# A change to a kernel

A Trainium2 kernel in Tile for eight cores. Each change is traced through the code before it is run; then its result is given, and at the end why.

## The inputs

From the reference program:

~~~python
D_MODEL = 1024
BATCH = 1
SEQ = 512
DEPTH = 1
DEC_BATCH = 1
DEC_SEQ = 256
PAST_LEN = 128
D_MIX = D_MODEL
D_ATT = D_MIX // 2
D_CONV = D_MIX - D_ATT
ATT_HEAD_DIM = 64
N_ATT_HEADS = D_ATT // (2 * ATT_HEAD_DIM)
N_MAPS = 2 * N_ATT_HEADS
V_HEAD_DIM = 2 * ATT_HEAD_DIM
CONV_WIDTH = 3
D_IN = 3 * D_ATT + 3 * D_CONV
Q_BLOCK = 128
NUM_BUCKETS = 32
MAX_DISTANCE = 128
N_GROUPS = 4
EXPERTS_PER_GROUP = 4
N_EXPERTS = N_GROUPS * EXPERTS_PER_GROUP
TOP_K_IN_GROUP = 2
D_EXPERT = 256
PLE_DIM = 256
EPS = 1e-6
kernel_name = "hymba_diffattn_shortconv_hmoe_encoder"
_drawn_inputs = setup_float32
def setup_float32(seed: int = 0) -> dict:
    key = jax.random.key(0)
    ks = jax.random.split(key, 26)
    f32 = jnp.float32
    nrm = lambda k, shape, s: jax.random.normal(k, shape, f32) * s
    gain = lambda k, shape: 1.0 + 0.02 * jax.random.normal(k, shape, f32)
    return {
        "x_prompt": nrm(ks[0], (BATCH, SEQ, D_MODEL), 1.0),
        "x_sample": nrm(ks[1], (DEC_BATCH, DEC_SEQ, D_MODEL), 1.0),
        "p_prompt": nrm(ks[2], (DEPTH, BATCH, SEQ, PLE_DIM), 1.0),
        "p_sample": nrm(ks[3], (DEPTH, DEC_BATCH, DEC_SEQ, PLE_DIM), 1.0),
        "norm_mix": gain(ks[4], (DEPTH, D_MODEL)),
        "w_in": nrm(ks[5], (DEPTH, D_MODEL, D_IN), D_MODEL ** -0.5),
        "q_norm": gain(ks[6], (DEPTH, ATT_HEAD_DIM)),
        "k_norm": gain(ks[7], (DEPTH, ATT_HEAD_DIM)),
        "lambda_q1": nrm(ks[8], (DEPTH, ATT_HEAD_DIM), 0.1),
        "lambda_k1": nrm(ks[9], (DEPTH, ATT_HEAD_DIM), 0.1),
        "lambda_q2": nrm(ks[10], (DEPTH, ATT_HEAD_DIM), 0.1),
        "lambda_k2": nrm(ks[11], (DEPTH, ATT_HEAD_DIM), 0.1),
        "attn_sub_norm": gain(ks[12], (DEPTH, V_HEAD_DIM)),
        "conv_w": nrm(ks[13], (DEPTH, CONV_WIDTH, D_CONV), CONV_WIDTH ** -0.5),
        "w_out": nrm(ks[14], (DEPTH, D_MIX, D_MODEL), D_MIX ** -0.5),
        "rel_bias": nrm(ks[15], (NUM_BUCKETS, N_MAPS), 0.1),
        "norm_ffn": gain(ks[16], (DEPTH, D_MODEL)),
        "w_group": nrm(ks[17], (DEPTH, D_MODEL, N_GROUPS), D_MODEL ** -0.5),
        "b_group": nrm(ks[18], (DEPTH, N_GROUPS), 0.01),
        "w_erouter": nrm(ks[19], (DEPTH, D_MODEL, N_EXPERTS), D_MODEL ** -0.5),
        "b_erouter": nrm(ks[20], (DEPTH, N_EXPERTS), 0.01),
        "w_gate_up": nrm(ks[21], (DEPTH, N_EXPERTS, D_MODEL, 2 * D_EXPERT), D_MODEL ** -0.5),
        "w_down": nrm(ks[22], (DEPTH, N_EXPERTS, D_EXPERT, D_MODEL), D_EXPERT ** -0.5),
        "w_ple_proj": nrm(ks[23], (DEPTH, PLE_DIM, D_MODEL), PLE_DIM ** -0.5),
        "w_ple_gate": nrm(ks[24], (DEPTH, D_MODEL, D_MODEL), D_MODEL ** -0.5),
        "ple_norm": gain(ks[25], (DEPTH, D_MODEL)),
    }
def setup_float32(seed=0):
    import zlib
    import numpy as np
    out = dict(_drawn_inputs(seed))
    spreads = {}
    factors = {'q_norm': 3.594,
     'k_norm': 2.901,
     'lambda_k1': 8.0,
     'lambda_q2': 8.0,
     'attn_sub_norm': 4.706,
     'norm_ffn': 2.847,
     'b_group': 6.245,
     'b_erouter': 5.25,
     'ple_norm': 7.369}
    for name, (base, spread) in spreads.items():
        noise = np.random.default_rng([zlib.crc32(name.encode()), seed]).standard_normal(out[name].shape)
        drawn = base * np.exp(spread * noise) if base else spread * noise
        out[name] = __import__('jax').numpy.asarray(drawn.astype(out[name].dtype))
    for name, factor in factors.items():
        out[name] = (out[name] * factor).astype(out[name].dtype)
    return out
def setup_inputs():
    return {k: jnp.asarray(v).astype(jnp.bfloat16) for k, v in setup_float32(0).items()}
~~~

## The kernel

This version passes the check below. Parts that the changes do not touch are left out, as marked.

~~~python
import numpy as np
import ml_dtypes
from concourse import mybir, bass
from concourse.libnrt import get_dma_mask_from_physical, logical_to_physical_core_id, PhysicalAddress
from concourse.kernels.custom_comms.operand import DstId, remote_transfer
F32 = mybir.dt.float32
BF = mybir.dt.bfloat16
FR = mybir.dt.float32r
I32 = mybir.dt.int32
ALU = mybir.AluOpType
ACT = mybir.ActivationFunctionType
AX = mybir.AxisListType
GROUP = [list(range(8))]
# ... lines 14 to 35 left out
def _consts():
    ident = np.eye(128)
    anti = np.eye(128)[::-1]
    blk = np.kron(np.eye(2), np.ones((64, 64))) / 64.0
    full = np.ones((128, 128)) / 128.0
    tri = np.triu(np.ones((128, 128)), 1)
    ones = np.ones((128, 128))
    iota1 = np.tile(np.arange(1, 129)[None, :], (128, 1))
    return np.concatenate([ident, anti, blk, full, tri, ones, iota1], axis=1).astype(ml_dtypes.bfloat16)
def p2p(tc, cc, sem, plan, post=None):
    for arm in tc.SwitchCoreId([mybir.EngineType.Pool], n=128):
        me = arm.logical % 8
        base = arm.logical - me
        ps = arm.pa.phys
        jobs = []
        for dr, dst, src, ne in plan(me):
            pd = logical_to_physical_core_id(base + dr, arm.node_id_4, trn_type="TRN2")
            jobs.append((get_dma_mask_from_physical(ps, pd), pd, dst, src, ne))
        jobs.sort(key=lambda j: bin(j[0]).count("1"))
        narrow = 0xFFFF
        for j in jobs:
            narrow &= j[0]
        taken, tr = 0, []
        for mask, pd, dst, src, ne in jobs:
            es = [e for e in range(16) if (mask & ~taken) >> e & 1]
            if mask == 0xFFFF and narrow != 0xFFFF:
                es.sort(key=lambda e: narrow >> e & 1)
            assert len(es) >= ne
            m = sum(1 << e for e in es[:ne])
            taken |= m
            pa = PhysicalAddress.from_phys(pd)
            tr.append(remote_transfer(dst_ids=[DstId(rid=pa.rid, pnc=pa.pnc)], dma_engine_mask=m,
                                      remote_sem=sem.sem, src=src, dst=dst))
# ... lines 69 to 74 stand in the diff
    onehot_d = nc.inline_tensor(_bucket_onehot(), name="k_onehot")
    msk = np.zeros((2, 128, 2), np.float32)
    msk[0, :, 1] = 1.0
    msk[1, :, 0] = 1.0
    msk_d = nc.inline_tensor(msk, name="k_halo")
    td = nc.dram_tensor("bias_line", [2, 1280], BF)
    pid = nc.sync.partition_id()
    s = pid % 2
    p = pid // 2
    with (
        tc.sbuf_pool(name="wts", bufs=1) as W,
        tc.sbuf_pool(name="sb", bufs=1) as B,
        tc.sbuf_pool(name="tmp", bufs=2) as TP,
        tc.psum_pool(name="ps", bufs=1) as PS,
    ):
        epst = W.tile([128, 1], F32, name="epst")
        nc.vector.memset(epst[:], EPS)
        warm = W.tile([128, 2], F32, name="warm")
        nc.vector.memset(warm[:], 1.0)
        def table(func):
            nc.scalar.activation(out=warm[:, 1:2], in_=warm[:, 0:1], func=func)
        def rsq(out, v, eps=True):
            if eps:
                nc.scalar.activation(out=out, in_=v, func=ACT.Sqrt, bias=epst[:v.shape[0], :], scale=1.0)
            else:
                nc.scalar.activation(out=out, in_=v, func=ACT.Sqrt)
            nc.vector.reciprocal(out, out)
        def acc(name="acc"):
            return PS.tile([128, 512], F32, tag="acc", bufs=4, name=name)
        def tpt(name="tpt"):
            return PS.tile([128, 1024], BF, tag="tpt", bufs=2, name=name)
        def small(name="small"):
            return PS.tile([128, 512], F32, tag="small", bufs=1, name=name)
# ... lines 108 to 117 stand in the diff
        xh = B.tile([2, 1024], BF, name="xh")
        cst = W.tile([128, 7 * 128], BF, name="cst")
        gmix = W.tile([128, 8], BF, name="gmix")
        win = W.tile([128, 6, 8, 128], BF, name="win")
        Q, K, V, BG, CG, XC = range(6)
        wv = ins["w_in"][0].rearrange("(k q) n -> q k n", q=128)
        halo = W.tile([128, 2], F32, name="halo")
        wg = W.tile([128, 8, 1024], BF, name="wg")
        oh = wg[0:32].rearrange("q k n -> q (k n)")[:, 0:1280]
        tline = wg[0:2].rearrange("q k n -> q (k n)")[:, 4096:5376]
        table(ACT.Sqrt)
        nc.scalar.dma_start(out=cst[:, 0:128], in_=consts_d[:, 0:128])
        for j in range(2):
            nc.sync.dma_start(out=xt[:, j, :], in_=xp[0, bass.ds(s * 256 + 128 * j, 128), :])
        with nc.allow_non_contiguous_dma(reason="small parameter vectors"):
            nc.scalar.dma_start(out=gmix[:], in_=ins["norm_mix"][0].rearrange("(k q) -> q k", q=128))
        nc.sync.dma_start(out=xt[:, 2, :], in_=xs[0, bass.ds(s * 128, 128), :])
        nc.sync.dma_start(out=win[:, K], in_=wv[:, :, bass.ds(p * 128 + K * 512, 128)])
        nc.sync.dma_start(out=oh[:, 0:512], in_=onehot_d[:, 256:768])
        nc.sync.dma_start(out=oh[:, 512:1024], in_=onehot_d[:, bass.ds(512 - s * 512, 512)])
        nc.sync.dma_start(out=oh[:, 1024:1280], in_=onehot_d[:, bass.ds(512 - s * 256, 256)])
        for blk_ in (Q, V, CG, XC, BG):
            nc.sync.dma_start(out=win[:, blk_], in_=wv[:, :, bass.ds(p * 128 + blk_ * 512, 128)])
# ... lines 141 to 152 left out
        with nc.allow_non_contiguous_dma(reason="small parameter vectors"):
# ... lines 154 to 159 left out
            for i, nm in enumerate(("lambda_q1", "lambda_k1", "lambda_q2", "lambda_k2")):
                gd.dma_start(out=lams[:, i, :], in_=ins[nm][0:1, :].to_broadcast([128, 64]))
        ident = cst[:, 0:128]
# ... lines 163 to 165 left out
        tri = cst[:, 512:640]
        ones = cst[:, 640:768]
        iota1 = cst[:, 768:896]
        wout = W.tile([128, 8, 1024], BF, name="wout")
# ... lines 170 to 184 left out
        for k in (4, 6, 0, 2):
            nc.sync.dma_start(out=wout[:, k:k + 2], in_=wo_v[:, k:k + 2])
        def load_mid():
            gd.tensor_copy(xres[0:1, 0:1], kvr[0:1, 0, 0:1])
# ... lines 189 to 198 left out
        def load_late():
            gd.tensor_copy(wg[0:1, 0, 0:1], call[0:1, 0, 0:1])
            wg_v = ins["w_ple_gate"][0].rearrange("(k q) n -> q k n", q=128)
            for k in range(0, 8, 2):
                nc.sync.dma_start(out=wg[:, k:k + 2], in_=wg_v[:, k:k + 2])
        def load_small():
            for w_ in (gple, wr[:, 0], gfb, brb):
                gd.tensor_copy(w_[0:1, 0:1], kvr[0:1, 0, 0:1])
            gd.memset(wr[:, :, 4:8], 0.0)
            gd.memset(brep[:], -3.0e38)
            with nc.allow_non_contiguous_dma(reason="router"):
                gd.dma_start(out=gfb[:], in_=ins["norm_ffn"][0].rearrange("(k q) -> q k", q=128))
                gd.dma_start(out=wr[:, :, 0:4], in_=ins["w_group"][0].rearrange("(k q) n -> q k n", q=128))
                gd.dma_start(out=wr[:, :, 8:24], in_=ins["w_erouter"][0].rearrange("(k q) n -> q k n", q=128))
            gd.dma_start(out=brb[:, 0:4], in_=ins["b_group"][0:1, :].to_broadcast([96, 4]))
            gd.dma_start(out=brb[:, 4:20], in_=ins["b_erouter"][0:1, :].to_broadcast([96, 16]))
            gd.dma_start(out=gple[:], in_=ins["ple_norm"][0:1, :].to_broadcast([96, 1024]))
        def router_weights():
            gd.tensor_copy(gT[:], gfb[:])
            gd.tensor_copy(brep[:, 0:4], brb[:, 0:4])
            gd.tensor_copy(brep[:, 8:24], brb[:, 4:20])
# ... lines 220 to 226 stand in the diff
            nc.vector.memset(zt[:, 0:512], 0.0)
            hhl = B.tile([128, 2, 8, 386], BF, name="hhl")
            ms = B.tile([128, 4], F32, name="ms")
            rr = B.tile([128, 4], F32, name="rr")
            id32 = W.tile([128, 128], F32, name="id32")
            nc.gpsimd.tensor_copy(id32[:], ident)
            bcol = W.tile([128, 4], F32, name="bcol")
            gcols = B.tile([128, 3], F32, name="gcols")
            cw32 = B.tile([128, 3], F32, name="cw32")
            nc.vector.memset(bcol[:], 0.0)
            nc.vector.memset(bcol[0:64, 0:1], 1.0 / 64.0)
            nc.vector.memset(bcol[64:128, 1:2], 1.0 / 64.0)
            nc.vector.memset(bcol[:, 2:3], 1.0 / 128.0)
            nc.vector.memset(ms[:, 3:4], 1.0)
            nc.vector.tensor_copy(gm32[:], gmix[:])
            gd.tensor_scalar(out=gcols[:, 0:1], in0=qg[:], scalar1=0.125, scalar2=None, op0=ALU.mult)
            gd.tensor_copy(gcols[:, 1:2], kg[:])
            gd.tensor_scalar(out=gcols[:, 2:3], in0=sg[:], scalar1=SUBSCALE, scalar2=None, op0=ALU.mult)
            gd.tensor_copy(cw32[:], cw[:])
            def square(j):
                junk = TP.tile([128, 1024], BF, name="junk", bufs=1)
# ... lines 248 to 253 left out
            def proj(o_, blk_, n, k0, k1):
                for k in range(k0, k1):
                    for l in range(2):
                        nc.tensor.matmul(o_[:, 0:n], lhsT=win[:, blk_, k, :], rhs=hhl[:, l, k, 0:n],
                                         start=k == 0 and l == 0, stop=k == 7 and l == 1)
            def xpose(k):
                t = tpt() if k % 2 else PS.tile([128, 1024], BF, tag="acc", bufs=4, name="tpa")
                for j in range(3):
                    nc.tensor.transpose(t[:, 128 * j:128 * j + 128], xt[:, j, 128 * k:128 * k + 128], ident)
                nc.scalar.activation(out=hhl[:, 0, k, 0:384], in_=t[:, 0:384], func=ACT.Copy, scale=gm32[:, k:k + 1])
                nc.vector.scalar_tensor_tensor(out=hhl[:, 1, k, 0:384], in0=t[:, 0:384], scalar=gm32[:, k:k + 1],
                                               in1=hhl[:, 0, k, 0:384], op0=ALU.mult, op1=ALU.subtract)
            def xpose_halo():
                t = tpt()
                for k in range(8):
                    nc.tensor.transpose(t[:, 2 * k:2 * k + 2], xh[:, 128 * k:128 * k + 128], ident[:2, :2])
                hf = TP.tile([128, 8, 2], F32, name="hf", bufs=1)
                nc.vector.tensor_tensor(out=hf[:], in0=t[:, 0:16].rearrange("q (k n) -> q k n", k=8),
                                        in1=gm32[:].unsqueeze(2).to_broadcast([128, 8, 2]), op=ALU.mult)
                nc.vector.tensor_copy(hhl[:, 0, :, 384:386], hf[:])
                nc.vector.tensor_tensor(out=hhl[:, 1, :, 384:386], in0=hf[:], in1=hhl[:, 0, :, 384:386],
                                        op=ALU.subtract)
            def sq_of(src, n=384):
                sq = TP.tile([128, 384], F32, name="sq")
# ... lines 278 to 285 left out
            def qk_scale(m_):
                y = TP.tile([128, 6], F32, name="y6")
                nc.vector.tensor_tensor(out=y[:], in0=m_[:, 0:6], in1=e6[:].rearrange("q j m -> q (j m)"), op=ALU.add)
                rsq(y[:], y[:], False)
                return y
            def spread(y, w, nj=3):
                o_ = small("spread")
                for j in range(nj):
                    if w == 2:
                        for m in range(2):
                            i = 2 * j + m
                            nc.tensor.matmul(o_[64 * m:64 * m + 64, 128 * j:128 * j + 128],
                                             lhsT=y[:, i:i + 1].to_broadcast([128, 64]), rhs=id32[:], start=True,
                                             stop=True)
                    else:
                        nc.tensor.matmul(o_[:, 128 * j:128 * j + 128], lhsT=y[:, j:j + 1].to_broadcast([128, 128]),
                                         rhs=id32[:], start=True, stop=True)
                return o_
            def gained(src, gcol, n=384):
                g_ = TP.tile([128, 384], F32, name="gd_")
                nc.scalar.activation(out=g_[:, 0:n], in_=src, func=ACT.Copy, scale=gcol)
                return g_
            def normed(src, sp, hi, lo):
                full = TP.tile([128, 384], F32, name="full", bufs=1)
                nc.vector.tensor_tensor(out=full[:], in0=src[:], in1=sp[:, 0:384], op=ALU.mult)
                nc.scalar.activation(out=hi, in_=full[:], func=ACT.Copy)
# ... lines 312 to 328 left out
            def bias_line(i_):
# ... lines 330 to 332 left out
                if i_ == 0:
                    nc.scalar.activation(out=tline[:, c0:c1], in_=tp_[0:2, 0:c1 - c0], func=ACT.Copy)
# ... lines 335 to 343 left out
            gd.tensor_scalar(out=e6[:], in0=ms[:, 0:3].unsqueeze(2).to_broadcast([128, 3, 2]), scalar1=EPS, scalar2=EPS,
                             op0=ALU.add, op1=ALU.mult)
# ... lines 346 to 356 left out
            def vproj(j):
                for k in range(8):
                    for l in range(2):
                        nc.tensor.matmul(vp[:, 128 * j:128 * j + 128], lhsT=hhl[:, l, k, 128 * j:128 * j + 128],
                                         rhs=win[:, V, k, :], start=k == 0 and l == 0, stop=k == 7 and l == 1)
# ... lines 362 to 370 left out
            vf = TP.tile([128, 384], F32, name="vf", tag="full", bufs=1)
            nc.vector.tensor_tensor(out=vf[:].rearrange("q (j n) -> q j n", j=3),
                                    in0=vp[:, 0:384].rearrange("q (j n) -> q j n", j=3),
                                    in1=rr[:, 0:3].unsqueeze(2).to_broadcast([128, 3, 128]), op=ALU.mult)
            nc.scalar.activation(out=kvo[:, 0, 384:768], in_=vf[:], func=ACT.Copy)
# ... lines 376 to 381 left out
            p2p(tc, cc, cc.sems[0], lambda r: [(r ^ 1, kvr[:], kvo[:], 16)])
            cc.wait_inc(cc.sems[0], 16, acquire=[kvr[:]])
# ... lines 384 to 394 left out
            nc.tensor.matmul(rbp[:, 384:386], lhsT=rr[:2, 3:4].to_broadcast([2, 128]), rhs=id32[:2, :2], start=True,
                             stop=True)
            wm_ = PS.tile([128, 512], F32, tag="otp", bufs=1, name="wm0")
            for _ in range(4):
                nc.tensor.matmul(wm_[:], lhsT=ident, rhs=cst[:, 0:512], start=True, stop=True)
            rb_ = B.tile([128, 386], F32, name="rb_")
            nc.scalar.activation(out=rb_[:], in_=rbp[:, 0:386], func=ACT.Copy)
# ... lines 402 to 407 left out
            nc.vector.tensor_reduce(out=lam[:, 0:2], in_=lj[:], axis=AX.X, op=ALU.add)
            nc.scalar.activation(out=lam[:, 0:2], in_=lam[:, 0:2], func=ACT.Exp)
            nc.vector.tensor_tensor(out=lam[:, 3:4], in0=lam[:, 1:2], in1=lam[:, 0:1], op=ALU.subtract)
            nc.vector.tensor_scalar(out=lam[:, 2:3], in0=lam[:, 3:4], scalar1=-(0.8 - 0.6), scalar2=None, op0=ALU.add)
            otp = PS.tile([128, 512], F32, tag="otp", bufs=1, name="otp")
            def scores1(j, m):
# ... lines 414 to 423 left out
                for c, kk in ((0, kvo), (half, kvr)):
# ... lines 425 to 428 left out
            def soft(j, scs):
                n = 512 if j < 2 else 256
                pr = []
                sums = TP.tile([128, 4], F32, name="sums")
                for m in range(2):
                    nmx = TP.tile([128, 1], F32, name="nmx", bufs=4)
                    nc.vector.tensor_reduce(out=nmx[:], in_=scs[m][:, 0:n], axis=AX.X, op=ALU.max, negate=True)
                    pt_ = TP.tile([128, 512], F32, name=f"pt{m}", bufs=3 - m)
                    nc.scalar.activation(out=pt_[:, 0:n], in_=scs[m][:, 0:n], func=ACT.Exp, bias=nmx[:], scale=1.0,
                                         accum_out=sums[:, m:m + 1])
                    pr.append(pt_)
                return pr, sums
            def mixed(j, pr, sums):
# ... lines 442 to 445 left out
                dg = TP.tile([128, 128], F32, name="dg", bufs=3)
                nc.scalar.activation(out=dg[:], in_=id32[:], func=ACT.Copy, scale=sums[:, 2:3])
                nc.vector.scalar_tensor_tensor(out=pr[0][:, 0:n], in0=pr[1][:, 0:n], scalar=sums[:, 3:4],
                                               in1=pr[0][:, 0:n], op0=ALU.mult, op1=ALU.add)
# ... lines 450 to 457 left out
            def trans_hi(j, at):
                n = 512 if j < 2 else 256
                ats = TP.tile([128, 2, 512], BF, name="ats", bufs=3)
                nc.scalar.activation(out=ats[:, 0, 0:n], in_=at[:, 0:n], func=ACT.Copy)
# ... lines 462 to 465 left out
            def pv(j, ats):
                nk = 4 if j < 2 else 2
                for k in range(nk):
                    src = kvo if k < nk // 2 else kvr
# ... lines 470 to 479 left out
            s0.append(scores1(0, 1))
# ... lines 481 to 504 left out
            for t_ in (1, 2):
                gd.tensor_scalar(out=cb[:], in0=yp[:, t_:t_ + 386], scalar1=cw32[:, t_:t_ + 1], scalar2=None, op0=ALU.mult)
                gd.tensor_tensor(out=ca[:], in0=ca[:], in1=cb[:], op=ALU.add)
# ... lines 508 to 522 left out
            nc.scalar.activation(out=osc[:, :, 0, :], in_=cnf[:], func=ACT.Copy)
# ... lines 524 to 526 left out
            p2p(tc, cc, cc.sems[6], lambda r: [(2 * q + r % 2, orc[:, r // 2, :], oc_v[:, q, :], 4) for q in range(4)])
            cc.wait_inc(cc.sems[6], 16, acquire=[orc[:]])
# ... lines 529 to 533 left out
            oy = TP.tile([128, 3], F32, name="oy")
# ... lines 535 to 537 left out
            def outproj(hh, a, src, first, last, qs=range(4)):
                cs = slice(512 * hh, 512 * hh + 512)
                if first:
                    nc.tensor.matmul(xps[hh][:96, :], lhsT=ident[:96, :96], rhs=xres[:, cs], start=True, stop=False)
                for q in qs:
                    for l in range(2):
                        nc.tensor.matmul(xps[hh][:96, :], lhsT=src[:, q, 96 * l:96 * l + 96],
                                         rhs=wout[:, 4 * a + q, cs], start=False, stop=last and q == 3 and l == 1)
            outproj(0, 1, orc, True, False, (0,))
# ... lines 547 to 551 left out
            nc.scalar.activation(out=osa[:, :, 0, :], in_=onf[:], func=ACT.Copy)
            nc.vector.tensor_tensor(out=osa[:, :, 1, :], in0=onf[:], in1=osa[:, :, 0, :], op=ALU.subtract)
            ov = osa[:].rearrange("q w a t -> q w (a t)")
            p2p(tc, cc, cc.sems[1], lambda r: [(2 * q + r % 2, ora[:, r // 2, :], ov[:, q, :], 4) for q in range(4)])
            cc.wait_inc(cc.sems[1], 16, acquire=[ora[:]])
            router_weights()
            outproj(0, 1, orc, False, False, (1, 2, 3))
            pT = B.tile([128, 2, 96], BF, name="pT")
            t = tpt()
            for k in range(2):
                nc.tensor.transpose(t[:, 96 * k:96 * k + 96], pe_in[:, 128 * k:128 * k + 128], ident[:96, :96])
            nc.vector.tensor_copy(pT[:], t[:, 0:192].rearrange("q (k n) -> q k n", k=2))
            outproj(1, 1, orc, True, False)
            x1f = xt[:96].rearrange("q j n -> q (j n)")[:, 0:2048].bitcast(F32)
            x1h = B.tile([96, 1024], BF, name="x1h")
            x1l = B.tile([96, 1024], BF, name="x1l")
            fin = B.tile([96, 2, 512], BF, name="fin")
            comb = B.tile([96, 8, 4], BF, name="comb")
            nc.vector.memset(comb[:, :, 3:4], 0.0)
            st = B.tile([96, 8], F32, name="st")
            x1T = B.tile([128, 2, 2, 4, 96], BF, name="x1T")
            rt = B.tile([96, 32], F32, name="rt")
            t1 = B.tile([96, 8], F32, name="t1")
            t2 = B.tile([96, 8], F32, name="t2")
            for t_ in (t1, t2):
                nc.vector.memset(t_[:], 1.0e38)
            def filler(n, name):
                wm_ = small(name)
                for _ in range(n):
# ... lines 581 to 589 stand in the diff
                                     accum_out=st[:, hh:hh + 1])
            def half_T(hh, l, src, t):
                for k in range(4):
                    c = 512 * hh + 128 * k
                    nc.tensor.transpose(t[:, 384 * l + 96 * k:384 * l + 96 * k + 96], src[:, c:c + 128],
                                        ident[:96, :96])
            def evac_hi(hh, t):
                nc.scalar.activation(out=x1T[:, hh, 0], in_=t[:, 0:384].rearrange("q (k n) -> q k n", k=4), func=ACT.Copy)
            def evac_lo(hh, t):
                nc.vector.tensor_copy(x1T[:, hh, 1], t[:, 384:768].rearrange("q (k n) -> q k n", k=4))
            lp = PS.tile([128, 512], F32, tag="otp", bufs=1, name="lp")
            def logits(hh, a_):
                for b_ in range(2 - a_):
                    for k in range(4):
                        nc.tensor.matmul(lp[:96, 0:24], lhsT=x1T[:, hh, a_, k, :], rhs=gwr[:, b_, 4 * hh + k, :],
                                         start=hh == 0 and a_ + b_ + k == 0, stop=hh == 1 and a_ == 1 and k == 3)
            outproj(0, 0, ora, False, True)
            nc.scalar.activation(out=x1h[:, 0:512], in_=xps[0][:96, :], func=ACT.Copy)
            spare(0)
            nc.vector.tensor_tensor(out=x1l[:, 0:512], in0=xps[0][:96, :], in1=x1h[:, 0:512], op=ALU.subtract)
            square_x1(0)
            nc.vector.tensor_scalar(out=st[:, 4:5], in0=st[:, 0:1], scalar1=EPS, scalar2=None, op0=ALU.add)
            outproj(1, 0, ora, False, True, (0, 1))
            th0 = tpt()
            half_T(0, 0, x1h, th0)
            evac_hi(0, th0)
            outproj(1, 0, ora, False, True, (2, 3))
            tl0 = tpt()
            half_T(0, 1, x1l, tl0)
            nc.scalar.activation(out=x1h[:, 512:1024], in_=xps[1][:96, :], func=ACT.Copy)
            spare(1)
            evac_lo(0, tl0)
            nc.vector.tensor_tensor(out=x1l[:, 512:1024], in0=xps[1][:96, :], in1=x1h[:, 512:1024], op=ALU.subtract)
            logits(0, 0)
            th1 = tpt()
            half_T(1, 0, x1h, th1)
# ... lines 626 to 639 left out
            for hh in range(2):
# ... lines 641 to 644 left out
                ep.append(e_)
            filler(12, "wm1")
            nc.vector.tensor_copy(comb[:, :, 2:3], st[:, 3:4].unsqueeze(1).to_broadcast([96, 8, 1]))
            lg = B.tile([96, 24], F32, name="lg")
            nc.vector.scalar_tensor_tensor(out=lg[:], in0=lp[:96, 0:24], scalar=st[:, 3:4], in1=brep[:], op0=ALU.mult,
                                           op1=ALU.add)
# ... lines 651 to 658 left out
                                 accum_out=rt[:, 9:10])
            el = B.tile([96, 16], F32, name="el")
            nc.vector.tensor_tensor(out=el[:].rearrange("q (g j) -> q g j", g=4),
                                    in0=lg[:, 8:24].rearrange("q (g j) -> q g j", g=4),
                                    in1=rt[:, 0:4].unsqueeze(2).to_broadcast([96, 4, 4]), op=ALU.add)
            m8 = rt[:, 16:24]
            nc.vector.max(out=m8, in_=el[:])
            nc.vector.tensor_copy(t2[:, 0:2], m8[:, 0:2])
            nc.vector.tensor_scalar(out=rt[:, 10:11], in0=m8[:, 0:1], scalar1=-1.0, scalar2=None, op0=ALU.mult)
            e16 = B.tile([96, 16], F32, name="e16")
            sel = B.tile([96, 16], F32, name="sel")
            nc.scalar.activation(out=e16[:], in_=el[:], func=ACT.Exp, bias=rt[:, 10:11], scale=1.0)
            for hh in range(2):
                junk = TP.tile([128, 1024], BF, name="junk", bufs=1)
                nc.scalar.activation(out=junk[:96, 0:512], in_=ep[hh][:96, :], func=ACT.Square, scale=1.0 / 32.0,
                                     accum_out=es_[:, hh:hh + 1])
                nc.scalar.activation(out=eh[:, 512 * hh:512 * hh + 512], in_=ep[hh][:96, :], func=ACT.Copy)
            nc.vector.match_replace(out=sel[:], in_to_replace=t2[:], in_values=el[:], imm_value=3.0e38)
            nc.vector.reciprocal(rt[:, 11:12], rt[:, 9:10])
            nc.vector.scalar_tensor_tensor(out=e16[:], in0=sel[:], scalar=2.0e38, in1=e16[:], op0=ALU.is_ge,
                                           op1=ALU.mult, accum_out=rt[:, 12:13])
# ... lines 680 to 744 stand in the diff
                    nc.vector.reciprocal(es_[:, 3:4], es_[:, 3:4])
                    gd.tensor_scalar(out=eh[:], in0=eh[:], scalar1=es_[:, 3:4], scalar2=0.5, op0=ALU.mult, op1=ALU.mult)
                    gd.tensor_tensor(out=eh[:], in0=eh[:], in1=gple[:], op=ALU.mult)
                    gd.tensor_tensor(out=x1f, in0=x1h[:], in1=x1l[:], op=ALU.add)
                for k in range(8):
                    src = gp[k // 2][:, 256 * (k % 2):256 * (k % 2) + 256]
                    if k // 2 % 2:
                        nc.vector.tensor_scalar(out=xg[:, k, :], in0=src, scalar1=gT[:, k:k + 1], scalar2=None,
                                                op0=ALU.mult)
                    else:
                        nc.scalar.activation(out=xg[:, k, :], in_=src, func=ACT.Copy, scale=gT[:, k:k + 1])
                acs = []
                for e in range(2):
                    gu = acc("gu")
                    for f in range(4):
                        for k in (0, 2, 1, 3, 4, 6, 5, 7):
                            nc.tensor.matmul(gu[:, 128 * f:128 * f + 128], lhsT=wgu[:, e, k, 128 * f:128 * f + 128],
                                             rhs=xg[:, k, CAP * e:CAP * e + CAP], start=k == 0, stop=k == 7)
                    th = TP.tile([128, 256], F32, name="th", tag="ats", bufs=3)
                    nc.scalar.activation(out=th[:], in_=gu[:, 0:256], func=ACT.Tanh, scale=0.5)
                    nc.vector.scalar_tensor_tensor(out=th[:], in0=th[:], scalar=1.0, in1=gu[:, 0:256], op0=ALU.add,
                                                   op1=ALU.mult)
                    ac = TP.tile([128, 256], BF, name="ac")
                    nc.vector.scalar_tensor_tensor(out=ac[:], in0=th[:], scalar=0.5, in1=gu[:, 256:512], op0=ALU.mult,
                                                   op1=ALU.mult)
                    acs.append(ac)
                    if e == 0 and rnd == 0:
                        count()
# ... lines 773 to 783 stand in the diff
                        for f in range(2):
                            nc.tensor.matmul(y_[:], lhsT=acs[e][:, 128 * f:128 * f + 128],
                                             rhs=wd[:, e, f, 512 * hh:512 * hh + 512], start=f == 0, stop=f == 1)
                        if e:
                            nc.vector.tensor_copy(ysb[:, e, 512 * hh:512 * hh + 512], y_[:])
# ... lines 789 to 811 stand in the diff
                tt = [PS.tile([128, 512], F32, tag=t_, bufs=1, name="sumT") for t_ in ("otp", "small")]
                zz = [acc("z0"), acc("z1")]
                x2 = win[:96, 0:2].rearrange("q b k n -> q (b k n)").bitcast(F32)
                for hh in range(2):
                    for k in range(4):
                        for i_, src in enumerate((x1h, x1l)):
                            nc.tensor.matmul(tt[hh][:, 96 * k:96 * k + 96],
                                             lhsT=src[:, 512 * hh + 128 * k:512 * hh + 128 * k + 128],
                                             rhs=ident[:96, :96], start=k + i_ == 0, stop=False)
                def total(hh):
                    cs = slice(512 * hh, 512 * hh + 512)
                    for k in range(4):
                        for r in range(8):
                            nc.tensor.matmul(tt[hh][:, 96 * k:96 * k + 96], lhsT=prcv[:, hh, r, 128 * k:128 * k + 128],
                                             rhs=ident[:96, :96], start=False, stop=k == 3 and r == 7)
                    for k in (0, 2):
                        nc.scalar.activation(out=x2T[:, hh, k:k + 2],
                                             in_=tt[hh][:, 96 * k:96 * k + 192].rearrange("q (k n) -> q k n", k=2),
                                             func=ACT.Copy)
                    for r in range(3):
                        gd.tensor_tensor(out=x1f[:, cs], in0=x1f[:, cs], in1=prcv[:, hh, r], op=ALU.add)
# ... lines 833 to 853 stand in the diff
                    nc.vector.tensor_tensor(out=fin[:, hh], in0=th2[:], in1=x2[:, cs], op=ALU.add)
                    sem = cc.sems[5 if hh == 0 else 9]
                    p2p(tc, cc, sem, lambda r: [(0, fall[:, hh, r], fin[:, hh], 16 if r < 4 else 8)],
                        post=lambda r: cc.wait_inc(sem, 96, acquire=[fall[:, hh]]) if r == 0 else None)
                for hh in range(2):
                    fv = fall[:, hh].rearrange("t (w u) d -> t w u d", u=2)
                    for u in range(2):
                        nc.sync.dma_start(out=o0[:, :, u, 512 * hh:512 * hh + 512], in_=fv[0:64, :, u, :])
                        nc.scalar.dma_start(out=o1[:, :, u, 512 * hh:512 * hh + 512], in_=fv[64:96, :, u, :])
            moe_round(0)
            nmax = nc.values_load(cnti[0:1, 0:1], min_val=0, max_val=768)
            with tc.If(nmax <= CAP, preferred_fallthrough_block=True) as fits:
                for hh in range(2):
                    scatter(0, hh)
                    send(hh)
                finish()
            with fits.Else():
                for hh in range(2):
                    scatter(0, hh)
                for rnd in range(1, 6):
                    moe_round(rnd)
# ... lines 875 to 879 left out
~~~

## The check

Each version is built for the chip and then run in the instruction-level simulator with its race detector on. The run must end, and the outputs must be finite and agree with the reference within bounds. A version can fail by a data race, a semaphore race, a deadlock, NaN or inf, wrong values, a read of memory that it has not written, or a refusal by the build. The simulator fills memory that was never written with NaN and refuses most reads of bytes that still belong to an earlier tile. Tile gives a tile its slot at its first write; tiles of one tag take their slots in the order in which the code first writes them, while other ready work may be reordered; a deadlock over slots is found when the kernel is built. The race detector takes semaphore waits and drains, with what follows from them, as order. Queue order serves between TensorE's matmuls and transposes, except in the row-tile case below; on another engine it does not order a compute instruction's write after an earlier compute instruction's read, whatever the distance. It also counts as data races, when nothing orders them, two engines on one PSUM bank and 32-partition quadrant, reads included; two matmuls from different row tiles of one tiling mode into one bank and quadrant; and two Pool instructions in which different Q7 cores both read or both write the same 16 partitions, the cores being counted from each operand's start partition. A wait on an engine's compute instruction covers its earlier compute instructions. Most reads of SBUF or PSUM bytes last written under another tensor's name are refused, padding included.

## Change 1, to the kernel above

~~~diff
--- before.py
+++ after.py
@@ -69,6 +69,14 @@
         cc.remote_dma_fused(tr)
         if post:
             post(me)
+def pieces(r):
+    out, row = [], 0
+    while row < 96:
+        t, q = divmod(96 * r + row, 128)
+        n = min(96 - row, 128 - q)
+        out.append((row, n, t, q))
+        row += n
+    return out
 def kernel(tc, ins, outs):
     nc = tc.nc
     consts_d = nc.inline_tensor(_consts(), name="k_consts")
@@ -108,10 +116,12 @@
         kvr = B.tile([128, 2, 768], BF, name="kvr")
         ora = B.tile([128, 4, 192], BF, name="ora")
         orc = B.tile([128, 4, 192], BF, name="orc")
-        hall = B.tile([96, 2, 8, 512], BF, name="hall")
-        call = B.tile([96, 8, 4], BF, name="call")
+        hb = B.tile([128, 8192], BF, name="hall")
+        hall = hb[:, 0:6144].rearrange("q (h r n) -> q h r n", h=2, r=6)
+        call = B.tile([128, 6, 4], BF, name="call")
         prcv = B.tile([96, 2, 8, 512], BF, name="prcv")
-        fall = hall
+        fall = hb[:96].rearrange("q (h r n) -> q h r n", h=2, r=8)
+        nc.gpsimd.memset(hb[:96, 6144:8192], 0.0)
         xp, xs = ins["x_prompt"], ins["x_sample"]
         gd = nc.gpsimd
         xt = B.tile([128, 3, 1024], BF, name="xt")
@@ -220,7 +230,7 @@
             gd.tensor_tensor(out=wrf[:], in0=wr[:], in1=gT[:].unsqueeze(2).to_broadcast([128, 8, 24]), op=ALU.mult)
             gd.tensor_copy(gwr[:, 0], wrf[:])
             gd.tensor_tensor(out=gwr[:, 1], in0=wrf[:], in1=gwr[:, 0], op=ALU.subtract)
-        with tc.collective(replica_groups=GROUP, shared_outs=[kvr[:], ora[:], orc[:], hall[:], call[:], prcv[:]],
+        with tc.collective(replica_groups=GROUP, shared_outs=[kvr[:], ora[:], orc[:], hb[:], call[:], prcv[:]],
                            sems=10) as cc, tc.manual_schedule(engines={mybir.EngineType.PE, mybir.EngineType.Activation, mybir.EngineType.DVE, mybir.EngineType.SP}):
             gm32 = B.tile([128, 8], F32, name="gm32")
             zt = TP.tile([128, 768], BF, name="zt", tag="full", bufs=1)
@@ -581,9 +591,12 @@
                     nc.tensor.matmul(wm_[:], lhsT=ident, rhs=cst[:, 0:512], start=True, stop=True)
             def spare(hh):
                 sem = cc.sems[2 if hh == 0 else 8]
-                inc = cc.remote_dma_broadcast_einops(hall[:, hh], x1h[:, 512 * hh:512 * hh + 512], remote_sem=sem,
-                                                     repeat="R p f -> S p R f")
-                cc.wait_inc(sem, inc, acquire=[hall[:, hh]])
+                def plan(r):
+                    ps_ = pieces(r)
+                    return [(d, hall[q:q + n, hh, t], x1h[row:row + n, 512 * hh:512 * hh + 512], 2 // len(ps_))
+                            for d in range(8) for row, n, t, q in ps_]
+                p2p(tc, cc, sem, plan)
+                cc.wait_inc(sem, 16, acquire=[hall[:, hh]])
             def square_x1(hh):
                 junk = TP.tile([128, 1024], BF, name="junk", bufs=1)
                 nc.scalar.activation(out=junk[:96, 0:512], in_=xps[hh][:96, :], func=ACT.Square, scale=1.0 / 32.0,
@@ -680,65 +693,67 @@
             nc.vector.reciprocal(rt[:, 13:14], rt[:, 12:13])
             nc.vector.tensor_scalar(out=comb[:, :, 0:2], in0=e16[:].rearrange("q (w e) -> q w e", w=8), scalar1=rt[:, 13:14], scalar2=rt[:, 11:12], op0=ALU.mult,
                                     op1=ALU.mult)
-            inc = cc.remote_dma_broadcast_einops(call[:], comb[:].rearrange("q w e -> q (w e)"), remote_sem=cc.sems[3],
-                                                 rearrange="R p (S e) -> S p R e")
-            cc.wait_inc(cc.sems[3], inc, acquire=[call[:]])
+            def plan_c(r):
+                ps_ = pieces(r)
+                return [(d, call[q:q + n, t], comb[row:row + n, d], 2 // len(ps_)) for d in range(8)
+                        for row, n, t, q in ps_]
+            p2p(tc, cc, cc.sems[3], plan_c)
+            cc.wait_inc(cc.sems[3], 16, acquire=[call[:]])
             load_late()
             nc.vector.tensor_tensor(out=es_[:, 2:3], in0=es_[:, 0:1], in1=es_[:, 1:2], op=ALU.add)
             nc.scalar.activation(out=es_[:, 3:4], in_=es_[:, 2:3], func=ACT.Sqrt, bias=epst[:96, :], scale=1.0)
             table(ACT.Tanh)
-            mk = B.tile([96, 8, 2], BF, name="mk")
+            mk = B.tile([128, 6, 2], BF, name="mk")
             nc.vector.tensor_scalar(out=mk[:], in0=call[:, :, 0:2], scalar1=0.0, scalar2=None, op0=ALU.is_gt)
-            c32 = B.tile([96, 8, 4], F32, name="c32")
+            c32 = B.tile([128, 6, 4], F32, name="c32")
             nc.vector.tensor_copy(c32[:], call[:])
             pp = PS.tile([128, 512], F32, tag="otp", bufs=1, name="pp")
-            ppv = pp[:96, 0:16].rearrange("q (r e) -> q r e", r=8)
-            nc.tensor.matmul(pp[:96, 0:16], lhsT=tri[:96, :96], rhs=mk[:].rearrange("q r e -> q (r e)"), start=True,
-                             stop=False)
-            for r in range(7):
-                nc.tensor.matmul(ppv[:, r + 1:8, :], lhsT=ones[:96, :96],
-                                 rhs=mk[:, r:r + 1, :].to_broadcast([96, 7 - r, 2]), start=False, stop=r == 6)
-            pos1 = B.tile([96, 16], F32, name="pos1")
-            nc.vector.scalar_tensor_tensor(out=pos1[:], in0=pp[:96, 0:16], scalar=1.0,
+            ppv = pp[:, 0:12].rearrange("q (r e) -> q r e", r=6)
+            nc.tensor.matmul(pp[:, 0:12], lhsT=tri, rhs=mk[:].rearrange("q r e -> q (r e)"), start=True, stop=False)
+            for r in range(5):
+                nc.tensor.matmul(ppv[:, r + 1:6, :], lhsT=ones, rhs=mk[:, r:r + 1, :].to_broadcast([128, 5 - r, 2]),
+                                 start=False, stop=r == 4)
+            pos1 = B.tile([128, 12], F32, name="pos1")
+            nc.vector.scalar_tensor_tensor(out=pos1[:], in0=pp[:, 0:12], scalar=1.0,
                                            in1=mk[:].rearrange("q r e -> q (r e)"), op0=ALU.add, op1=ALU.mult)
             cnt = B.tile([1, 2], F32, name="cnt")
             cnti = B.tile([1, 1], I32, name="cnti")
             def count():
                 cntp = small("cntp")
-                for r in range(8):
-                    nc.tensor.matmul(cntp[0:1, 0:2], lhsT=ones[:96, 0:1], rhs=mk[:, r, :], start=r == 0, stop=r == 7)
+                for r in range(6):
+                    nc.tensor.matmul(cntp[0:1, 0:2], lhsT=ones[:, 0:1], rhs=mk[:, r, :], start=r == 0, stop=r == 5)
                 nc.vector.tensor_reduce(out=cnt[:, 0:1], in_=cntp[0:1, 0:2], axis=AX.X, op=ALU.max)
                 nc.vector.tensor_copy(cnti[:], cnt[:, 0:1])
-            psend = wout[:96].rearrange("q k n -> q (k n)").rearrange("q (h r n) -> q h r n", h=2, r=8)
-            pg = win[:96, 0:2].rearrange("q b k n -> q (b k n)").rearrange("q (r e c) -> q r e c", r=8, e=2)
-            pw = win[:96, 2:4].rearrange("q b k n -> q (b k n)").rearrange("q (r e c) -> q r e c", r=8, e=2)
+            psend = wout[:].rearrange("q k n -> q (k n)")[:, 0:6144].rearrange("q (h r n) -> q h r n", h=2, r=6)
+            pg = win[:, 0:2].rearrange("q b k n -> q (b k n)")[:, 0:1536].rearrange("q (r e c) -> q r e c", r=6, e=2)
+            pw = win[:, 2:4].rearrange("q b k n -> q (b k n)")[:, 0:1536].rearrange("q (r e c) -> q r e c", r=6, e=2)
             xg = hhl[:, 0].rearrange("q k n -> q (k n)")[:, 0:2048].rearrange("q (k n) -> q k n", k=8)
-            ptw = hhl[:, 1].rearrange("q k n -> q (k n)")[:, 0:1536].rearrange("q (e r n) -> q e r n", e=2, r=8)
+            ptw = hhl[:, 1].rearrange("q k n -> q (k n)")[:, 0:1536].rearrange("q (e r n) -> q e r n", e=2, r=6)
             ysb = win[:, 4:6].rearrange("q b k n -> q b (k n)")
             def moe_round(rnd):
                 if rnd == 0:
                     pos = pos1
                 else:
-                    pos = TP.tile([96, 16], F32, name="posr")
+                    pos = TP.tile([128, 12], F32, name="posr")
                     nc.vector.tensor_scalar(out=pos[:], in0=pos1[:], scalar1=-float(CAP * rnd), scalar2=None,
                                             op0=ALU.add)
-                for r in range(8):
+                for r in range(6):
                     for e in range(2):
-                        nc.vector.tensor_scalar(out=pg[:, r, e, :], in0=iota1[:96, :],
+                        nc.vector.tensor_scalar(out=pg[:, r, e, :], in0=iota1,
                                                 scalar1=pos[:, 2 * r + e:2 * r + e + 1],
                                                 scalar2=c32[:, r, 2:3], op0=ALU.is_equal, op1=ALU.mult)
                 if rnd == 0:
                     filler(4, "wm3")
                 gp = [acc("xgp") for _ in range(4)]
-                for r in range(8):
+                for r in range(6):
                     for k in range(8):
                         nc.tensor.matmul(gp[k // 2][:, 256 * (k % 2):256 * (k % 2) + 256],
                                          lhsT=hall[:, k // 4, r, 128 * (k % 4):128 * (k % 4) + 128],
                                          rhs=pg[:, r].rearrange("q e c -> q (e c)"), start=r == 0 and k % 2 == 0,
-                                         stop=r == 7 and k % 2 == 1)
-                for r in range(8):
+                                         stop=r == 5 and k % 2 == 1)
+                for r in range(6):
                     for e in range(2):
-                        nc.vector.tensor_scalar(out=pw[:, r, e, :], in0=iota1[:96, :],
+                        nc.vector.tensor_scalar(out=pw[:, r, e, :], in0=iota1,
                                                 scalar1=pos[:, 2 * r + e:2 * r + e + 1],
                                                 scalar2=c32[:, r, e:e + 1], op0=ALU.is_equal, op1=ALU.mult)
                 if rnd == 0:
@@ -773,11 +788,11 @@
                 tw = []
                 for e in range(2):
                     t_ = tpt()
-                    for r in range(8):
-                        nc.tensor.transpose(t_[:, 96 * r:96 * r + 96], pw[:, r, e, :], ident[:96, :96])
+                    for r in range(6):
+                        nc.tensor.transpose(t_[:, 128 * r:128 * r + 128], pw[:, r, e, :], ident)
                     tw.append(t_)
-                nc.scalar.activation(out=ptw[:, 0], in_=tw[0][:, 0:768].rearrange("q (r n) -> q r n", r=8), func=ACT.Copy)
-                nc.vector.tensor_copy(ptw[:, 1], tw[1][:, 0:768].rearrange("q (r n) -> q r n", r=8))
+                nc.scalar.activation(out=ptw[:, 0], in_=tw[0][:, 0:768].rearrange("q (r n) -> q r n", r=6), func=ACT.Copy)
+                nc.vector.tensor_copy(ptw[:, 1], tw[1][:, 0:768].rearrange("q (r n) -> q r n", r=6))
                 for hh in range(2):
                     for e in range(2):
                         y_ = acc("yp_")
@@ -789,23 +804,25 @@
                         else:
                             nc.scalar.activation(out=ysb[:, e, 512 * hh:512 * hh + 512], in_=y_[:], func=ACT.Copy)
             def scatter(rnd, hh):
-                for r in range(8):
+                for r in range(6):
                     o_ = acc("so")
                     for e in range(2):
-                        nc.tensor.matmul(o_[:96, :], lhsT=ptw[:, e, r, :], rhs=ysb[:, e, 512 * hh:512 * hh + 512],
+                        nc.tensor.matmul(o_[:], lhsT=ptw[:, e, r, :], rhs=ysb[:, e, 512 * hh:512 * hh + 512],
                                          start=e == 0, stop=e == 1)
                     if rnd:
-                        nc.vector.tensor_tensor(out=psend[:, hh, r], in0=o_[:96, :], in1=psend[:, hh, r], op=ALU.add)
+                        nc.vector.tensor_tensor(out=psend[:, hh, r], in0=o_[:], in1=psend[:, hh, r], op=ALU.add)
                     elif r % 2:
-                        nc.vector.tensor_copy(psend[:, hh, r], o_[:96, :])
+                        nc.vector.tensor_copy(psend[:, hh, r], o_[:])
                     else:
-                        nc.scalar.activation(out=psend[:, hh, r], in_=o_[:96, :], func=ACT.Copy)
+                        nc.scalar.activation(out=psend[:, hh, r], in_=o_[:], func=ACT.Copy)
             x2T = x1T[:].rearrange("q a b k n -> q (a b) k n")
             def send(hh):
                 sem = cc.sems[4 if hh == 0 else 7]
-                inc = cc.remote_dma_broadcast_einops(prcv[:, hh], psend[:, hh], remote_sem=sem,
-                                                     rearrange="R p S f -> S p R f")
-                cc.wait_inc(sem, inc, acquire=[prcv[:, hh]])
+                def plan(r):
+                    return [(d, prcv[row:row + n, hh, r], psend[q:q + n, hh, t], 2 // len(pieces(d)))
+                            for d in range(8) for row, n, t, q in pieces(d)]
+                p2p(tc, cc, sem, plan)
+                cc.wait_inc(sem, 16, acquire=[prcv[:, hh]])
             o0 = outs[0][0].rearrange("(u w t) d -> t w u d", u=2, w=4)
             o1 = outs[1][0].rearrange("(u w t) d -> t w u d", u=2, w=4)
             def finish():
@@ -833,21 +850,25 @@
                     nc.vector.tensor_tensor(out=x2[:, cs], in0=prcv[:, hh, 3], in1=prcv[:, hh, 4], op=ALU.add)
                     for r in range(5, 8):
                         nc.vector.tensor_tensor(out=x2[:, cs], in0=x2[:, cs], in1=prcv[:, hh, r], op=ALU.add)
-                    nc.vector.tensor_tensor(out=x2[:, cs], in0=x2[:, cs], in1=x1f[:, cs], op=ALU.add)
-                def gate(h_, hh):
-                    for k in range(4):
+                    if hh == 0:
+                        nc.vector.tensor_tensor(out=x2[:, cs], in0=x2[:, cs], in1=x1f[:, cs], op=ALU.add)
+                def gate(h_, hh, ks=range(4)):
+                    for k in ks:
                         nc.tensor.matmul(zz[h_][:96, :], lhsT=x2T[:, hh, k, :],
                                          rhs=wg[:, 4 * hh + k, 512 * h_:512 * h_ + 512], start=hh == 0 and k == 0,
                                          stop=hh == 1 and k == 3)
                 total(0)
                 gate(0, 0)
                 total(1)
-                gate(1, 0)
+                gate(1, 0, (0, 1))
                 gate(0, 1)
+                gate(1, 0, (2, 3))
                 gate(1, 1)
                 for hh in range(2):
                     cs = slice(512 * hh, 512 * hh + 512)
                     th2 = TP.tile([96, 512], F32, name="th2", tag="pt1")
+                    if hh:
+                        nc.vector.tensor_tensor(out=x2[:, cs], in0=x2[:, cs], in1=x1f[:, cs], op=ALU.add)
                     nc.scalar.activation(out=th2[:], in_=zz[hh][:96, :], func=ACT.Tanh, scale=0.5)
                     nc.vector.scalar_tensor_tensor(out=th2[:], in0=th2[:], scalar=1.0, in1=eh[:, cs], op0=ALU.add,
                                                    op1=ALU.mult)
~~~

### Trace

**Step 1. Hunks in order.**
- `pieces(r)` is new: it maps rank rows 0..95 to (row, n, tile t, partition q) in a 6×128 layout.
- `hb` [128, 8192] replaces `hall`. `hall` is now a view of columns 0:6144, `fall` a view of `hb[:96]`, `call` becomes [128, 6, 4], and a Pool memset covers `hb[:96, 6144:8192]`.
- `shared_outs` names `hb[:]`.
- `spare`, the `call` exchange and `send` drop `remote_dma_broadcast_einops` for `p2p`, waiting for 16 on sems 2/8, 3 and 4/7.
- `mk`, `c32`, `pp`, `pos1`, `count`, `psend`, `pg`, `pw`, `ptw`, `moe_round` and `scatter` go from 8×96 to 6×128.
- In `finish`, `gate` takes `ks`, the gate order changes, and one DVE add of `x1f` moves for `hh == 1`.

**Step 2. `pieces` by hand.** For r=0, divmod(0,128)=(0,0) and n=96 gives (0,96,0,0). For r=1, 96 gives t=0, q=96, n=32; then row 32 is 128, giving (32,64,1,0). For r=2: (0,64,1,64) and (64,32,2,0). For r=3, 288=2·128+32 gives (0,96,2,32). r=4 starts at 384=3·128 and the pattern repeats; r=7 starts at 672=5·128+32 and gives (0,96,5,32). The union is 768 rows, 6 tiles of 128, disjoint and complete. So each of `hall[:, hh]` and `call` is written on all 128 partitions. The DMAs shift partitions, and both sides take partitions from dim 0, as the Trainium skill's SBUF page requires.

**Step 3. Do the semaphores reach 16 and no more?** What a transfer adds is read from passing calls: sem 6 has four senders with `ne`=4 and waits for 16; `fin` has 4·16+4·8 and waits for 96. So each engine adds one. In `spare`, a sender gives each destination `2 // len(ps_)` per piece: one piece with 2, or two pieces with 1. That is 2 per sender, and 8 senders make 16. `plan_c` is the same. In `send` the pieces are those of the destination d, so each sender again gives d exactly 2, and the sum is 16. All eight senders must be complete before 16 is reached, so an early pass by a partial count is not possible. Each of the sems 2, 8, 3, 4, 7 is used once on either branch of the `If`.

**Step 4. Can `assert len(es) >= ne` fail?** Each rank needs 8·2=16 engines. The passing `fin` call takes 8 engines from each rank 4..7 to rank 0 and 16 from ranks 0..3, which puts cross-half masks at 8 or more and same-half at 16, if the other pairs are like those to rank 0. Jobs are sorted narrow first. The four narrow destinations need 8 engines in all; the last one, with at most 7 taken, still finds one in any 8-wide mask whichever engines the mask names, and a two-engine job finds at most 6 taken. The full masks then take the remaining 8; the last pair sees 14 taken and 2 free. The assertion holds for every rank. The destination d equal to `me` already occurs in the sem 6 plan. The largest fused call has 16 transfers (r=1, 2, 5, 6); the Trainium skill does not state a limit for that call.

**Step 5. The shared buffer.** `hall[:,0]` is columns 0..3071 and `hall[:,1]` 3072..6143; `fall[:,0]` is 0..4095 and `fall[:,1]` 4096..8191. Can a remote `fin` land on rank 0 while rank 0 still reads `hall`? The reads are the `lhsT=hall[...]` matmuls in `moe_round`. `scatter` matmuls come after these on PE, `psend` is evacuated from them, and `send` ships `psend`. A rank's `fin` follows its `total`, which reads `prcv` acquired by a wait of 16 that includes rank 0's two counts. So every `fin` follows the last `hall` read, even where `fall[:,0]` crosses into the old `hall[:,1]`. The overflow branch has lines left out (875–879); what is printed sends after the rounds only in the fitting branch.

**Step 6. Who writes `fall` on ranks 1..7?** Only rank 0 acquires it, yet the closing `dma_start` of `fv` is printed without a rank condition, so every core reads `hb[:96, 0:8192]`. Columns 0:6144 hold `hall`, received; columns 6144:8192 would be unwritten. `nc.gpsimd.memset(hb[:96, 6144:8192], 0.0)` closes exactly that, under the same tile name. Partitions 96..127 of those columns are not read. On rank 0 the memset must precede remote writes to `fall[:,1,4:8]`: later Pool results such as `gcols` and `id32` are waited on by DVE, ACT or PE work that feeds `psend`, and a wait on a compute instruction covers the engine's compute instructions issued before it; so, if Pool issues the memset ahead of them, as is likely, it is ordered before rank 0's `send`.

**Step 7. Routing arithmetic.** `tri` is `triu(…, 1)` at full 128, so `pp` counts earlier tokens of the tile. For r=0, `ones` adds tile 0 to tiles 1..5 with a [128,5,2] broadcast; for r=4, to tile 5 with [128,1,2] and `stop`. `pos1` has 12 columns, and the top index is 2·5+1=11. `pg` and `pw` take 6·2·128=1536 of 2048 columns. `count` sums 6 tiles over 128 partitions. In `gp`, start is set only at r=0 with even k; the odd k at r=0 finds its bits cleared and overwrites, which agrees with the skill's PSUM page on zero regions. The stop is at r=5 with odd k.

**Step 8. Transposes and scatter.** Six 128-wide BF transposes fill 768 of the 1024 columns of `tpt`, one 2 KiB bank, with even unit-step runs. `ptw` is 2·6·128=1536 columns. `o_[:]` is [128,512] F32, one bank. `psend` takes 6144 of `wout`'s 8192 columns. Per half the `acc` tag is used 6 times instead of 8; each tile is evacuated by ACT or DVE in the same iteration, so a slot four tiles back is always freed by earlier work. The two `zz` tiles follow those evacuations too. No cycle appears.

**Step 9. `send` direction.** The sender's `psend[q:q+n, hh, t]` goes to `prcv[row:row+n, hh, r]` on d, with (row,n,t,q) from `pieces(d)`. That is d's tokens in the global layout, stored by sender r, and all 96 rows of all 8 r are filled before `total` reads them. `call[q:q+n, t]` gets `comb[row:row+n, d]`, and columns 0:2, 2:3 and 3:4 of `comb` all have printed writers.

**Step 10. `finish`.** `gate(1,0,(0,1))` opens `zz[1]` with start at k=0; (2,3) and `gate(1,1)` continue, with stop at the end. `gate(0,1)` between them works in `zz[0]`, another bank, so no start clears the other's bits. The x1f add for hh=0 stays in `total`; for hh=1 it stands in the last loop before `fin[:,1]` reads `x2`. It is made once per half, and its Pool inputs were issued in `total(1)`. Both inputs start at partition 0, so no quadrant mismatch arises.

**Step 11. Space.** `hb` has the same 16 KiB per partition as the old `hall`; the small tiles shrink. No growth.

**Step 12. Weighing.** No fault was found. The riskiest new access is the read of `fall` columns 6144:8192 on ranks other than 0, which the `memset` of `hb[:96, 6144:8192]` closes; next is the engine allotment, closed by the count in step 4. What remains uncertain is how the builder takes up to 16 one-engine transfers in one fused call. The forecast is a pass.

Verdict before the run: it passes the check (chance of passing: 80 in 100).

### Result

The version passed the check.

## Why change 1 passed

A near version read memory that it had not written, or went out of bounds:

~~~text
concourse.bass_interp.WorkerFailure: Worker process crashed during simulation: 2 (exit code 1), 3 (exit code 1), 4 (exit code 1), 5 (exit code 1), 6 (exit code 1), 7 (exit code 1), 8 (exit code 1)
Worker 2 raised RuntimeError: Attempt to read data for sbuf tensor hall_115 (id: 11) accessed memory that's partially uninitialized
(The other workers' errors are in this exception's `raised`, and on stderr.)
~~~

From that version to this one:

~~~diff
--- before.py
+++ after.py
@@ -122,4 +122,5 @@
         prcv = B.tile([96, 2, 8, 512], BF, name="prcv")
         fall = hb[:96].rearrange("q (h r n) -> q h r n", h=2, r=8)
+        nc.gpsimd.memset(hb[:96, 6144:8192], 0.0)
         xp, xs = ins["x_prompt"], ins["x_sample"]
         gd = nc.gpsimd
~~~

The weakest place is the tail of `hb`. In the earlier kernel `hall` was [96, 2, 8, 512] and every core received all of it, so `fall = hall` could be read in full on any core. Now `hall` covers columns 0:6144, while `fall` still covers all 8192. Only rank 0 receives into `fall`, since the lambda that `finish` gives to `p2p` sends `fin` to destination 0 alone. Yet the closing `dma_start(... in_=fv[0:64, :, u, :])` and its `nc.scalar` twin are printed without a rank condition. On ranks 1 to 7 nothing else printed writes columns 6144:8192, 2048 columns.

`nc.gpsimd.memset(hb[:96, 6144:8192], 0.0)` fills exactly those, on the 96 partitions read, under the tile's own name.

The near version lacks only that line. Its message lists workers 2 to 8 as failed, not 1; the one error printed, worker 2's, names tensor `hall_115`, "partially uninitialized". Seven failing workers match the seven cores that never receive `fall`; that worker 1 is rank 0 is likely, as the message does not say so. The rule, a refused read of unwritten memory, comes from the check and the message.

The repartition is sound: `pieces` covers 768 rows as 6 × 128, and every receiver gains 8 × 2 = 16.

The trace in hindsight. The forecast was right. Step 6 decided it: it found the unconditional read of `fall` on ranks 1 to 7 and the memset closing it. 

Four steps rest on less than printed code. Step 3's once "on either branch" and step 5's overflow path depend on left-out lines. Step 4 infers mask widths from the `fin` call; `assert len(es) >= ne` not failing settles the allotment for this run. Step 6 orders the memset through later Pool work, though Pool is not among the `manual_schedule` engines; the pass shows no race reported, not which edge did it. The doubt about 16 transfers in one fused call is settled for the build and the simulator; the check does not run the version on a chip.

To carry over. When a receive buffer is narrowed but a wider view of it is reused later, list per core who writes the leftover columns; a read without a rank condition needs a writer on every core.
